# A change to a kernel

A Trainium2 kernel in Tile. Each change is traced through the code before it is run; then its result is given, and at the end why.

## The inputs

From the reference program:

~~~python
D_MODEL = 1024
BATCH = 1
SEQ = 512
DEPTH = 1
PLE_DIM = 256
CONV_WIDTH = 1024
CONV_K = 3
N_HEADS = 4
QK_DIM = 1024
V_DIM = 2048
DK = QK_DIM // N_HEADS
DV = V_DIM // N_HEADS
CHUNK = 64
EPS = 1e-6
SPLIT_SIZES = (CONV_WIDTH, CONV_WIDTH, CONV_WIDTH, CONV_WIDTH,
               QK_DIM, QK_DIM, V_DIM, V_DIM, V_DIM, N_HEADS, N_HEADS,
               D_MODEL, D_MODEL)
N_IN = sum(SPLIT_SIZES)
SPLIT_POINTS = tuple(int(s) for s in np.cumsum(SPLIT_SIZES)[:-1])
kernel_name = "hybrid_shortconv_mlstm_gated_merge"
_drawn_inputs = setup_inputs
def setup_inputs(seed: int = 0) -> dict:
    key = jax.random.key(seed)
    ks = jax.random.split(key, 16)
    nrm = jax.random.normal
    f32 = jnp.float32
    x = nrm(ks[0], (BATCH, SEQ, D_MODEL), f32)
    p = nrm(ks[1], (DEPTH, BATCH, SEQ, PLE_DIM), f32)
    g_mix = 1.0 + 0.02 * nrm(ks[2], (DEPTH, D_MODEL), f32)
    w_in = nrm(ks[3], (DEPTH, D_MODEL, N_IN), f32) * D_MODEL ** -0.5
    conv_w = nrm(ks[4], (DEPTH, CONV_K, CONV_WIDTH), f32) * CONV_K ** -0.5
    conv_b = 0.02 * nrm(ks[5], (DEPTH, CONV_WIDTH), f32)
    w_a_out = nrm(ks[6], (DEPTH, CONV_WIDTH, D_MODEL), f32) * CONV_WIDTH ** -0.5
    gb_noise = 0.1 * nrm(ks[7], (DEPTH, 2 * N_HEADS), f32)
    f_offset = jnp.concatenate([jnp.zeros((N_HEADS,), f32), jnp.linspace(3.0, 6.0, N_HEADS, dtype=f32)])
    b_gates = gb_noise + f_offset
    g_head = 1.0 + 0.02 * nrm(ks[8], (DEPTH, V_DIM), f32)
    w_b_out = nrm(ks[9], (DEPTH, V_DIM, D_MODEL), f32) * V_DIM ** -0.5
    w_o = nrm(ks[10], (DEPTH, D_MODEL, D_MODEL), f32) * D_MODEL ** -0.5
    g_ple = 1.0 + 0.02 * nrm(ks[11], (DEPTH, D_MODEL), f32)
    w_ple_gate = nrm(ks[12], (DEPTH, D_MODEL, D_MODEL), f32) * D_MODEL ** -0.5
    w_ple = nrm(ks[13], (DEPTH, PLE_DIM, D_MODEL), f32) * PLE_DIM ** -0.5
    g_final = 1.0 + 0.02 * nrm(ks[14], (D_MODEL,), f32)
    return {"x": x, "p": p, "g_mix": g_mix, "w_in": w_in, "conv_w": conv_w,
            "conv_b": conv_b, "w_a_out": w_a_out, "b_gates": b_gates,
            "g_head": g_head, "w_b_out": w_b_out, "w_o": w_o, "g_ple": g_ple,
            "w_ple_gate": w_ple_gate, "w_ple": w_ple, "g_final": g_final}
def setup_inputs(seed=0):
    import zlib
    import numpy as np
    out = dict(_drawn_inputs(seed))
    spreads = {}
    factors = {'g_mix': 4.185,
     'conv_b': 44.696,
     'g_head': 64.0,
     'g_ple': 64.0,
     'g_final': 8.251,
     'p': 8.0,
     'w_ple_gate': 8.0,
     'w_ple': 8.0}
    for name, (base, spread) in spreads.items():
        noise = np.random.default_rng([zlib.crc32(name.encode()), seed]).standard_normal(out[name].shape)
        drawn = base * np.exp(spread * noise) if base else spread * noise
        out[name] = __import__('jax').numpy.asarray(drawn.astype(out[name].dtype))
    for name, factor in factors.items():
        out[name] = (out[name] * factor).astype(out[name].dtype)
    return out
~~~

## The kernel

This version passes the check below. Parts that the changes do not touch are left out, as marked.

~~~python
from collections import deque
from contextlib import ExitStack
import concourse.bass as bass
import concourse.tile as tile
from concourse import mybir
from concourse.masks import make_identity
from concourse._compat import with_exitstack
F32 = mybir.dt.float32
F32R = mybir.dt.float32r
AF = mybir.ActivationFunctionType
ALU = mybir.AluOpType
P = 128
S = 512
NT = S // P
D = 1024
KT = D // P
PLE = 256
NH = 4
DK = 256
DV = 512
EPS = 1e-6
NEG = -1e30
XA, BA, CA, ZA = 0, 1024, 2048, 3072
Q, K, V, O, ZB = 4096, 5120, 6144, 8192, 10240
IG, GA, GB = 12288, 12296, 13320
HC = 4
HH = HC // 2
CW = 512
NRAW = 4
@with_exitstack
def hybrid_block(ctx, tc, x, p, g_mix, w_in, conv_w, conv_b, w_a_out, b_gates, g_head,
# ... lines 32 to 34 left out
    ET = mybir.EngineType
    ctx.enter_context(tc.manual_schedule(engines={ET.PE, ET.Activation, ET.DVE, ET.Pool}))
    const = ctx.enter_context(tc.tile_pool(name="const", bufs=1))
    wraw = ctx.enter_context(tc.tile_pool(name="wraw", bufs=NRAW))
    wsplit = ctx.enter_context(tc.tile_pool(name="wsplit", bufs=2))
    ps_mm = ctx.enter_context(tc.tile_pool(name="ps_mm", bufs=4, space=bass.MemoryType.PSUM))
    ps_x = ctx.enter_context(tc.tile_pool(name="ps_x", bufs=4, space=bass.MemoryType.PSUM))
    dram = ctx.enter_context(tc.tile_pool(name="dram", bufs=1, space=bass.MemoryType.DRAM))
    def open_pool(name, bufs=1, **kw):
        c = tc.tile_pool(name=name, bufs=bufs, reuse_waits="tile", **kw)
        return c, c.__enter__()
    def close(*cs):
        for c in cs:
            c.__exit__(None, None, None)
# ... lines 49 to 55 left out
    H2 = S // 2
    def chunk(view, k0, pieces):
        got, pos = [], 0
        for c, n in pieces:
            got.append((view[:, k0:k0 + HC, c:c + n], slice(0, HC), slice(pos, pos + n)))
            pos += n
        chunks.append(got)
        return len(chunks) - 1
    def block(view, pieces, halves=(0, HC)):
        for k0 in halves:
            operands.append((chunk(view, k0, pieces), []))
    def pair(view, p1, p2, on_dve=0):
        where = ((p1, 0), (p1, HC), (p2, HC), (p2, 0)) if on_dve == 2 else ((p1, 0), (p1, HC), (p2, 0), (p2, HC))
        b11, b21, b12, b22 = (chunk(view, k, p) for p, k in where)
        if on_dve == 2:
            b12, b22 = b22, b12
        e2, e3 = (dve if on_dve >= n else None for n in (2, 1))
        t3 = [(b12, b22, e3)]
        operands.extend([(b11, [(b11, b12, None)]), (b21, [] if e3 else t3), (b11, [(b11, b22, e2)]),
                         (b22, t3 if e3 else []), (b11, [(b11, b21, e2)]), (b12, []), (b11, [])])
# ... lines 76 to 108 left out
    for i, (r, add) in enumerate(operands):
        last_use[r] = i
        for to, c, eng in add:
# ... lines 112 to 115 left out
    raws, splits, pieces, active, fresh = {}, {}, deque(), [], []
    def load_raw(between=None):
        i = state["raw"]
        state["raw"] += 1
        raws[i] = spare[i] if i in spare else wraw.tile([P, HC, CW], F32, name=f"wraw{i}", tag="wraw")
        for src, ks, cs in chunks[i]:
            nc.sync.dma_start(raws[i][:, ks, cs], src)
            if between:
                between = between()
        if i in begun:
            active.append(begin_sum(i))
    def add_chunk(to, c, ks):
        for src, _, cs in chunks[c]:
            nc.gpsimd.dma_start(raws[to][:, ks, cs], src[:, ks, :], accum_op=ALU.add)
    def begin_sum(i):
        yield
        yield
        for h in range(2):
            add_chunk(i, begun[i], slice(HH * h, HH * h + HH))
    def load_free():
        while state["raw"] < len(chunks):
            i = state["raw"]
            if (spare[i] is None) if i in spare else (sum(c not in spare for c in raws) >= NRAW):
                break
            load_raw()
    def split_tiles(i, h):
        parts = [wsplit.tile([P, HH, CW], F32R, name=f"w{u}{i}{h}", tag=f"w{u}{h}", align_bytes=256)
                 for u in ("hi", "lo")]
        splits.setdefault(i, []).append(parts)
        return raws[operands[i][0]][:, HH * h:HH * h + HH, :], *parts
    def split_half(i, h, e_lo=None):
        t, hi, lo = split_tiles(i, h)
        act.activation(hi, t, AF.Copy)
        (e_lo or dve).tensor_tensor(lo, t, hi.bitcast(F32), ALU.subtract)
        ks = slice(HH * h, HH * h + HH)
        for to, c, eng in operands[i][1]:
            if eng is not None:
                eng.tensor_tensor(raws[to][:, ks, :], raws[to][:, ks, :], raws[c][:, ks, :], ALU.add)
            else:
                add_chunk(to, c, ks)
        if h == 1:
            done(i)
    def done(i):
        for c in [c for c in raws if last_use[c] == i]:
            del raws[c]
        load_free()
    def queue_split():
        i = state["split"]
        if i < len(operands):
            state["split"] = i + 1
            pieces.extend((i, h) for h in range(2))
    def next_operand(follow=True):
        i = state["use"]
        state["use"] += 1
        while pieces:
            split_half(*pieces.popleft())
        if follow:
            queue_split()
        got = splits.pop(i)
        return [[got[kt // HH][u][:, kt % HH, :] for kt in range(HC)] for u in range(2)]
    def tick():
        new = [g for g in fresh if not next(g, True)]
        fresh.clear()
        if pieces:
            split_half(*pieces.popleft())
        active[:] = [g for g in active if not next(g, True)] + new
    def step(*some):
        tick()
        fresh.extend(g for g in some if g is not None)
    def drain():
        while active or fresh:
            tick()
    def mm3(ps, a, b, first, last, **kw):
        pe.matmul(ps, lhsT=a[0], rhs=b[0], start=first, stop=False, **kw)
        pe.matmul(ps, lhsT=a[0], rhs=b[1], start=False, stop=False, **kw)
        pe.matmul(ps, lhsT=a[1], rhs=b[0], start=False, stop=last, **kw)
    def cut(hi, lo, src, scale=None):
        if scale is None:
            act.activation(hi, src, AF.Copy)
            dve.tensor_tensor(lo, src, hi.bitcast(F32), ALU.subtract)
        else:
            act.activation(hi, src, AF.Copy, scale=scale)
            dve.scalar_tensor_tensor(lo, src, scale, hi.bitcast(F32), ALU.mult, ALU.subtract)
    def newton(e, a, r):
        dve.tensor_tensor(e, a, r, ALU.mult)
        dve.tensor_tensor(e, e, r, ALU.mult)
        dve.tensor_scalar(e, e, -0.5, 1.5, ALU.mult, ALU.add)
    ident = const.tile([P, P], F32, name="ident")
    make_identity(nc, ident)
    cmask = const.tile([P, P], F32, name="cmask")
# ... lines 206 to 208 left out
    mhalf = const.tile([P, NT], F32, name="mhalf")
    pool.memset(mhalf, -0.5)
    ones = const.tile([P, 1], F32, name="ones")
    dve.memset(ones, 1.0)
    nmr = const.tile([64, S], F32R, name="nmr", align_bytes=256)
    pool.memset(nmr.bitcast(F32), 0.0)
    sel = const.tile([64, NH, P], F32R, name="sel", align_bytes=256)
    pool.memset(sel.bitcast(F32), 0.0)
    ple_d = dram.tile([P, NT, D], F32, name="ple_d")
    yt_d = [dram.tile([P, 2, HC, H2], F32, name=f"yt_d{h}") for h in range(NH)]
    qk_d = {h: dram.tile([P, 4, S], F32, name=f"qk_d{h}") for h in (1, 3)}
    sg_d = [dram.tile([P, NT, CW], F32, name=f"sg_d{g}") for g in range(4)]
    z_d = {h: dram.tile([P, NT, DV], F32, name=f"z_d{h}") for h in (1, 3)}
    hn_ctx, hnp = open_pool("hn", side="right")
    hn_hi = hnp.tile([P, KT, S], F32R, name="hn_hi", align_bytes=256)
    hn_lo = hnp.tile([P, KT, S], F32R, name="hn_lo", align_bytes=256)
    hn = (hn_hi, hn_lo)
    hs_ctx, hsp = open_pool("hs", side="right")
    hs = {i: [hsp.tile([P, HC, H2], F32R, name=f"hs{i}{u}", align_bytes=256) for u in range(2)] for i in (1, 0, 3, 2)}
    tp_ctx, tp = open_pool("temps")
    def temp(tag, name=None, dt=F32):
        return tp.tile([P, S], dt, name=name or tag, tag=tag, bufs={"c": 3}.get(tag, 2))
    order = ["ma", "mb"]
    def bank(m, tag=None):
        return ps_mm.tile([P, S], F32, name="mm", tag=tag or order[m // 2], bufs=2)
    def block_fm(post=None):
        pss = [None] * 4
        for c in range(2):
            w = next_operand()
            for m in range(4):
                if c == 0:
                    pss[m] = bank(m)
                for kt in range(HC):
                    mm3(pss[m], [u[kt][:, m * P:(m + 1) * P] for u in w], [u[:, c * HC + kt, :] for u in hn],
                        c == 0 and kt == 0, c == 1 and kt == HC - 1)
                step(post(m, pss[m]) if c == 1 else None)
    def block_tm(lhs, post):
        pss = [None] * NT
        for c, (parts, k0) in enumerate(lhs):
            w = next_operand()
            for t in range(NT):
                if c == 0:
                    pss[t] = bank(t)
                for kt in range(HC):
                    mm3(pss[t], [u[:, k0 + kt, t * P:(t + 1) * P] for u in parts], [u[kt] for u in w],
                        c == 0 and kt == 0, c == len(lhs) - 1 and kt == HC - 1)
                step(post(t, pss[t]) if c == len(lhs) - 1 else None)
    def strassen(lhs, sink, fm=False, groups=1, place=None, at_once=False):
        acc, bb, cc, sn, sv = ([None, None] for _ in range(5))
        def product(j, banks, tag, task):
            for g in range(groups):
                w = next_operand()
                x = lhs[j * groups + g]
                for i in range(2):
# ... lines 263 to 273 left out
                    step(task(i) if g == groups - 1 else None)
        def snap(to, i, tag, src, scale):
            to[i] = temp(tag)
            act.activation(to[i], src, AF.Copy, scale=scale)
        def out(u, v, op, n, t):
            c = place(n, t) if place else temp("c")
            dve.tensor_tensor(c, u, v, op)
            return c
        def t1(i):
            snap(sn, i, "s", acc[i], 1.0)
            yield
        def t2(i):
            c = out(sn[i], bb[i], ALU.add, 0, i)
            yield
            yield from sink(0, i, c)
        def t3(i):
            snap(sv, i, "v", cc[i], 1.0)
            yield
        def t5(i):
            snap(sn, i, "s", acc[i], -1.0)
            c = out(sn[i], cc[i], ALU.subtract, 1, i)
            yield
            yield from sink(1, i, c)
        def t6(i):
            snap(sn, i, "s", acc[i], -1.0)
            c = out(sn[i], sv[i], ALU.subtract, 1, 2 + i)
            if not at_once:
                yield
            yield from sink(1, 2 + i, c)
# ... lines 303 to 311 left out
    def sink_conv(c, u, v, ya, ct):
# ... lines 313 to 316 left out
        def taps(f):
            to = v[:, part[f]]
            dve.tensor_scalar(to, u[:, f, 2:], w[f][2], None, ALU.mult)
            for j in range(2):
                dve.scalar_tensor_tensor(to, u[:, f, j:j + H2], w[f][j], to, ALU.mult, ALU.add)
        def put(src, h):
            if not ya:
                ya.extend(hp.tile([P, KT, S], F32R, name=f"ya{i}", tag=t, align_bytes=256) for i, t in enumerate(("qk", "vv")))
            to = [t[:, c:c + 2, h * H2:(h + 1) * H2] for t in ya]
            src = src.rearrange("p (f s) -> p f s", f=2)
            act.activation(to[0], src, AF.Copy)
            yield
            dve.tensor_tensor(to[1], src, to[0].bitcast(F32), ALU.subtract)
        def split(t):
            return t.rearrange("p (f s) -> p f s", f=2)
        def first(i, src):
            if i == 0:
                held["x"] = src
                return
            dve.memset(u[:, :, :2], 0.0)
            dve.tensor_tensor(u[:, :, 2:], split(held["x"]), split(src), ALU.mult)
            for f in range(2):
                yield
                taps(f)
        def second(i, src):
            if i == 0:
                for f in range(2):
                    dve.scalar_tensor_tensor(v[:, part[f]], v[:, part[f]], b[f], src[:, part[f]], ALU.add, ALU.mult)
                return
            z = temp("e", "cz")
            act.activation(z, src, AF.Sigmoid)
            dve.tensor_tensor(v, v, src, ALU.mult)
            yield
            dve.tensor_tensor(v, v, z, ALU.mult)
            yield
            yield from put(v, 0)
        def third(i, src):
            if i == 0:
                held["b"] = src
                return
            z = temp("e", "cz")
            act.activation(z, src, AF.Sigmoid)
            g = held["g"] = ct[0]
            dve.tensor_tensor(g, held["b"], src, ALU.mult)
            yield
            dve.tensor_tensor(g, g, z, ALU.mult)
        def fourth(i, src):
            if i == 0:
                held["x"] = ct[1]
                act.activation(held["x"], src, AF.Copy)
                yield
                return
            dve.tensor_copy(u[:, :, :2], u[:, :, H2:])
            dve.tensor_tensor(u[:, :, 2:], split(held["x"]), split(src), ALU.mult)
            g = held["g"]
# ... lines 372 to 377 left out
            yield
            yield from put(g, 1)
        def sink(n, t, src):
            yield from ((first, fourth), (second, third))[n][t // 2](t % 2, src)
        return sink
    start_ctx, sp = open_pool("start")
    pin = sp.tile([P, NT, PLE], F32, name="pin", tag="hsf0", align_bytes=256)
# ... lines 385 to 388 left out
    raws[0] = wraw.tile([P, HC, CW], F32, name="wraw0", tag="wraw")
    def load_ple(n):
        for src, ks, cs in chunks[0][2 * n:2 * n + 2]:
            nc.sync.dma_start(raws[0][:, ks, cs], src)
# ... lines 393 to 395 left out
    def keep_warm(n):
        for _ in range(n):
            pe.matmul(warm, lhsT=hn_lo[:, 0, :P], rhs=hn_lo[:, 0, :], start=True, stop=True)
    keep_warm(6)
    pT = [sp.tile([P, 2, S], F32R, name=f"pT{i}", tag="pT" if i else "hsf1", align_bytes=256) for i in range(2)]
    wg = sp.tile([P, KT, P], F32R, name="wg", align_bytes=256)
    prow = sp.tile([64, P], F32, name="prow")
    wg_raw = sp.tile([P, KT, 2 * NH], F32, name="wg_raw")
    bg = sp.tile([NH, 2], F32, name="bg")
    ss = sp.tile([P, NT], F32, name="ss")
    tmp = [sp.tile([P, NT], F32, name=f"rtmp{i}") for i in range(3)]
    ples = [temp(u, f"ple{i}") for i, u in enumerate("cccessvv")]
    xin = sp.tile([P, NT, D], F32, name="xin", tag="xin")
    hnf = sp.tile([P, KT, S], F32, name="hnf")
    sq = hnf[:, 0:2, :].rearrange("p k s -> p (k s)")
    x_v = x[0].rearrange("(t p) d -> p t d", p=P)
    for i in range(2):
# ... lines 413 to 416 left out
    load_raw()
    nc.gpsimd.dma_start(prow[0:8, :], g_mix[0].rearrange("(c p) -> c p", p=P))
    nc.gpsimd.dma_start(prow[8:32, :], conv_w[0].rearrange("j (c p) -> (j c) p", p=P))
    nc.gpsimd.dma_start(prow[32:40, :], conv_b[0].rearrange("(c p) -> c p", p=P))
    nc.gpsimd.dma_start(prow[40:56, :], g_head[0].rearrange("(c p) -> c p", p=P))
    nc.gpsimd.dma_start(prow[56:64, :], g_ple[0].rearrange("(c p) -> c p", p=P))
    nc.gpsimd.dma_start(wg_raw, w_in_v[:, :, IG:IG + 2 * NH])
    nc.gpsimd.dma_start(bg, b_gates[0].rearrange("(g h) -> h g", g=2))
    prm = const.tile([P, 64], F32, name="prm")
    gm = prm[:, 0:8]
# ... lines 427 to 431 left out
    def turn_p(k):
        pt = bank(k)
        for t in range(NT):
            pe.transpose(pt[:, t * P:(t + 1) * P], pin[:, t, k * P:(k + 1) * P], ident)
        return pt
    def square_x(t):
        act.activation(sq, xin[:, t, :], AF.Square, accum_out=ss[:, t:t + 1])
    def power_x(t):
        dve.tensor_scalar(tmp[0][:, t:t + 1], ss[:, t:t + 1], 1.0 / D, EPS, ALU.mult, ALU.add)
        pool.tensor_tensor(tmp[1][:, t:t + 1], tmp[0][:, t:t + 1], mhalf[:, :1], ALU.pow)
    def scale_x(t):
        a, r, e = (u[:, t:t + 1] for u in tmp)
        dve.scalar_tensor_tensor(e, r, a, r, ALU.mult, ALU.mult)
        dve.tensor_scalar(e, e, -0.5, 1.5, ALU.mult, ALU.add)
        dve.tensor_scalar(xin[:, t, :], xin[:, t, :], r, e, ALU.mult, ALU.mult)
    def turn_x(k):
        pt = ps_x.tile([P, S], F32, name="pt", tag="x")
        for t in range(NT):
            pe.transpose(pt[:, t * P:(t + 1) * P], xin[:, t, k * P:(k + 1) * P], ident)
        cut(hn_hi[:, k, :], hn_lo[:, k, :], pt, gm[:, k:k + 1])
    def join_x(k):
        dve.tensor_tensor(hnf[:, k:k + 2, :], hn_hi[:, k:k + 2, :].bitcast(F32), hn_lo[:, k:k + 2, :].bitcast(F32), ALU.add)
    def keep_ple(t, n, ps, on_dve=False):
        u = ples[4 * n + t]
        if on_dve:
            dve.tensor_copy(u, ps)
        else:
            act.activation(u, ps, AF.Copy)
    for h in range(2):
        split_tiles(0, h)
    def split_quarter(q, e_lo):
        hi, lo = (u[:, q % HH, :] for u in splits[0][q // HH])
        raw = raws[0][:, q, :]
        act.activation(hi, raw, AF.Copy)
        e_lo.tensor_tensor(lo, raw, hi.bitcast(F32), ALU.subtract)
    def quarter(q):
        hi, lo = (u[:, q % HH, :] for u in splits[0][q // HH])
        return hi, lo, raws[0][:, q, :]
    def low(hi, lo, src):
        dve.tensor_tensor(lo, src, hi.bitcast(F32), ALU.subtract)
    ptp = turn_p(0)
    dve.tensor_copy(pT[0][:, 0, :], ptp)
    hi, lo, raw = quarter(0)
    act.activation(hi, raw, AF.Copy)
    low(pT[0][:, 0, :], pT[1][:, 0, :], ptp)
    low(hi, lo, raw)
# ... lines 478 to 489 left out
    def ple_part(ps, n, k, t):
        mm3(ps, [u[:, k, t * P:(t + 1) * P] for u in pT], [whi[2 * n + k], wlo[2 * n + k]], k == 0, k == 1)
    pss = [ps_x.tile([P, S], F32, name="mmp", tag="x") for t in range(NT)]
    for i, (a, b) in enumerate(((pT[0], whi), (pT[1], whi), (pT[0], wlo))):
        for t in range(NT):
            pe.matmul(pss[t], lhsT=a[:, 0, t * P:(t + 1) * P], rhs=b[0], start=i == 0, stop=False)
    for t in range(NT):
        ple_part(pss[t], 0, 1, t)
    power_x(0)
    keep_ple(0, 0, pss[0], True)
    power_x(1)
    for hi, lo, raw in quarters:
        act.activation(hi, raw, AF.Copy)
        low(hi, lo, raw)
    keep_ple(1, 0, pss[1])
# ... lines 505 to 516 left out
    pt = ps_x.tile([P, S], F32, name="pt", tag="x")
# ... lines 518 to 530 left out
        src = wg_raw[:, :, g * NH:(g + 1) * NH]
# ... lines 532 to 536 left out
    for n in range(2):
        for t in range(NT):
            nc.sync.dma_start(ple_d[:, t, n * CW:(n + 1) * CW], ples[4 * n + t])
    load_free()
    pss = [bank(m) for m in range(4)]
# ... lines 542 to 544 left out
    for h in range(2):
        for m in range(4):
            for kt in range(HH):
                mm3(pss[m], [u[:, kt, m * P:(m + 1) * P] for u in w[h]], [u[:, h * HH + kt, :] for u in hn],
                    h == 0 and kt == 0, False)
            if h == 0:
                turn_x(HC + m)
# ... lines 552 to 555 left out
    def left():
        a11, a12 = (hnf[:, c * HC:(c + 1) * HC, :H2] for c in range(2))
        a21, a22 = (hnf[:, c * HC:(c + 1) * HC, H2:] for c in range(2))
        hsf = [sp.tile([P, HC, H2], F32, name=f"hsf{i}", tag=f"hsf{i}", align_bytes=256) for i in range(2)]
        yield
# ... lines 561 to 566 left out
        low = None
        for i, src, scale in ((0, hsf[0], 1.0), (3, a12, 1.0), (1, hsf[1], -1.0), (2, a21, 1.0)):
            act.activation(hs[i][0], src, AF.Copy, scale=scale)
            if low:
                dve.scalar_tensor_tensor(*low)
            low = (hs[i][1], src, scale, hs[i][0].bitcast(F32), ALU.mult, ALU.subtract)
            yield
        dve.scalar_tensor_tensor(*low)
    hq = [[u[:, c * HC:(c + 1) * HC, v * H2:(v + 1) * H2] for u in hn] for c, v in ((0, 0), (1, 0), (1, 1))]
    hn_lhs = [hq[0], hq[1], hs[0], hs[3], hs[1], hs[2], hq[2]]
    def keep_qk(m, ps, wait=None):
        u = temp("eevv"[m], "qk_s")
        act.activation(u, ps, AF.Copy)
        if wait is None:
            nc.gpsimd.dma_start(qk_d[1][:, m, :], u)
        else:
            wait.append(u)
        yield
    rows = sp.tile([NH, 8, S], F32, name="rows", tag="xin")
    li, lf, la, u1, off, bcf, ul0f, mxf = (rows[:, i, :] for i in range(8))
    bc, ul0, mx, lfv = (u.rearrange("h (t l) -> h t l", l=P) for u in (bcf, ul0f, mxf, lf))
    PAIR = {(j, t): t * (t + 1) // 2 + j for t in range(NT) for j in range(t + 1)}
    ul = rows[:, 2:5, :].rearrange("h a b -> h (a b)").rearrange("h (n s) -> h n s", s=P)
    mrow = lf
    carry = const.tile([NH, NT], F32, name="carry")
    def gate_rows():
# ... lines 593 to 598 left out
        act.activation(la, lf, AF.Abs)
        act.activation(la, la, AF.Exp, scale=-1.0)
        yield
        dve.tensor_scalar(u1, la, 1.0, None, ALU.add)
# ... lines 603 to 612 left out
        yield
        act.activation(ul[:, 0, :], ul0[:, 0, :], AF.Copy)
        for t in range(1, NT):
            n0, n1 = PAIR[(0, t - 1)], PAIR[(0, t)]
            act.activation(ul[:, n1:n1 + t, :], ul[:, n0:n0 + t, :], AF.Identity, bias=bc[:, t - 1, P - 1:P])
            act.activation(ul[:, n1 + t, :], ul0[:, t, :], AF.Copy)
        for t in range(NT):
            if t == 0:
# ... lines 621 to 625 left out
            if t % 2:
                yield
        act.activation(nmr[0:NH], mxf, AF.Copy, scale=-1.0)
        dve.scalar_tensor_tensor(mrow, mxf, -1.0, bcf, ALU.mult, ALU.subtract)
        yield
        ptc = ps_x.tile([P, S], F32, name="ptc", tag="x")
# ... lines 632 to 636 left out
        yield
        act.activation(colsb, ptc[:, :56], AF.Copy)
    colsb = const.tile([P, 56], F32, name="colsb")
    enm = const.tile([P, NT, NH], F32, name="enm")
    cols = const.tile([P, 8, NT], F32, name="cols")
    w = next_operand()
    psg = ps_x.tile([P, S], F32, name="psg", tag="x")
    for k in range(KT):
        pe.matmul(psg, lhsT=wg[:, k, :], rhs=hn_hi[:, k, :], start=k == 0, stop=False)
        pe.matmul(psg, lhsT=wg[:, k, :], rhs=hn_lo[:, k, :], start=False, stop=k == KT - 1)
    active.append(gate_rows())
    active.append(left())
    for m in range(4):
        for kt in range(HC):
            mm3(pss[m], [u[kt][:, m * P:(m + 1) * P] for u in w], [u[:, HC + kt, :] for u in hn],
                False, kt == HC - 1)
        step(keep_qk(m, pss[m]))
    def sink_gate(g):
        def sink(n, t, src):
            sg = temp("e", "sg") if n == 0 and t > 1 else src
            act.activation(sg, src, AF.Sigmoid)
            nc.scalar.dma_start(sg_d[g + n][:, t, :], sg)
            yield
        return sink
    qk_0 = []
    block_fm(lambda m, ps: keep_qk(m, ps, qk_0))
    drain()
    close(start_ctx)
    POFF = [0, 512, 896, 1152]
    T0 = [0, 128, 256, 384]
    def ptile(u, j, t):
        a = POFF[j] + (t - j) * P
        return u[:, a:a + P]
    def turn(h, y):
        yc = hp.tile([P, 2, 2, HC, H2], F32, name="yc", tag="vv", align_bytes=256)[:, 0]
        pts = {}
        for i in range(3):
            for v in range(2 * i - 2, 2 * i) if i else ():
                act.activation(yc[:, :, v, :], pts[v].rearrange("p (h s) -> p h s", h=2), AF.Copy,
                               scale=gh[:, 4 * h + v:4 * h + v + 1])
            for v in range(2 * i, 2 * i + 2) if i < 2 else ():
                pts[v] = ps_x.tile([P, S], F32, name="pty", tag="x")
                for t in range(NT):
                    pe.transpose(pts[v][:, t * P:(t + 1) * P], y[:, t, v * P:(v + 1) * P], ident)
            if i < 2:
                yield
        nc.gpsimd.dma_start(yt_d[h], yc)
    def qk_tile():
        both = hp.tile([P, 2, 4, S], F32R, name="qk", tag="qk", align_bytes=256)
        return [both[:, i] for i in range(2)]
    def recut(h, qk):
        for _ in range(7):
            yield
        raw = hp.tile([P, 2, 4, S], F32, name="qk_raw", tag="vv", align_bytes=256)[:, 0]
# ... lines 691 to 700 left out
    def scores(h, qk, pr, pp, done):
# ... lines 702 to 709 left out
        pnb = ps_x.tile([P, S], F32, name="pnb", tag="x")
        pe.matmul(pnb, lhsT=sel[:, h, :], rhs=nmr, start=True, stop=True)
        yield
        negb = hq2.tile([P, S], F32, name="negb")
        act.activation(negb, pnb, AF.Copy)
        negd = hq2.tile([P, NT, P], F32, name="negd")
        dve.tensor_tensor(negd, negb.rearrange("p (t l) -> p t l", l=P),
# ... lines 717 to 720 left out
        for k in range(NT + 3):
            if k < NT:
                t0 = min(T0[k], 256)
                sc[k] = ps_x.tile([P, S], F32, name="sc", tag="x")
                for d in range(2):
                    mm3(sc[k][:, t0:S], [u[:, 2 + d, k * P:(k + 1) * P] for u in qk],
                        [u[:, d, t0:S] for u in qk], d == 0, d == 1)
                e[k] = temp("e")
                for t in range(k, NT):
                    c = 4 * PAIR[(k, t)] + h
                    src = negd[:, t, :] if t == k else negb[:, t * P:(t + 1) * P]
                    act.activation(e[k][:, t * P:(t + 1) * P], src, AF.Exp, bias=colsb[:, c:c + 1])
            sl = {j: slice(POFF[j], POFF[j] + S - T0[j]) for j in range(k - 3, k) if 0 <= j < NT}
            if k - 2 in sl:
                act.activation(pr[0][:, sl[k - 2]], pp[:, sl[k - 2]], AF.Copy)
            if k - 3 in sl:
                dve.tensor_tensor(pr[1][:, sl[k - 3]], pp[:, sl[k - 3]], pr[0][:, sl[k - 3]].bitcast(F32), ALU.subtract)
            if k - 1 in sl:
                j = k - 1
                dve.scalar_tensor_tensor(pp[:, sl[j]], sc[j][:, T0[j]:], DK ** -0.5, e[j][:, T0[j]:], ALU.mult, ALU.mult)
            if k - 3 in sl and k - 3 > 0:
                pool.tensor_tensor(pp[:, T0[k - 3]:S], pp[:, T0[k - 3]:S], pp[:, sl[k - 3]], ALU.add)
            yield
            if k == NT:
                done()
    def head(h, qk):
        vv = []
        def sink_qk(n, t, src):
            fs, ps = slice(2 * (t % 2), 2 * (t % 2) + 2), slice(t // 2 * H2, (t // 2 + 1) * H2)
            src = src.rearrange("p (f s) -> p f s", f=2)
            if n == 1:
                nc.gpsimd.dma_start(qk_d[h + 1][:, fs, ps], src)
                return
            if not qk:
                qk.extend(qk_tile())
            cut(*[u[:, fs, ps] for u in qk], src)
            yield
        if h == 2:
            strassen(hn_lhs, sink_qk, True)
        pr = [hq2.tile([P, 1280], F32R, name=f"pr{i}", align_bytes=256) for i in range(2)]
        pp = hq2.tile([P, 1280], F32, name="pp")
        gt = []
        def sink_vo(n, t, src):
            if n == 0:
                if not vv:
                    both = hp.tile([P, 2, NT, DV], F32R, name="vv", tag="vv", align_bytes=256)
                    vv.extend(both[:, i] for i in range(2))
                act.activation(vv[0][:, t, :], src, AF.Copy)
                if t < 2:
                    yield
                dve.tensor_tensor(vv[1][:, t, :], src, vv[0][:, t, :].bitcast(F32), ALU.subtract)
            elif h % 2:
                so = temp("e", "so")
                act.activation(so, src, AF.Sigmoid)
                dve.tensor_tensor(gt[0][:, t, :], gt[0][:, t, :], so, ALU.mult)
# ... lines 776 to 778 left out
        def scored():
            both = hp.tile([P, 2, NT, DV], F32, name="gty", tag="qk", align_bytes=256)
            gt.extend(both[:, i] for i in range(2))
            if h % 2:
                nc.gpsimd.dma_start(gt[0], z_d[h])
        active.append(scores(h, qk, pr, pp, scored))
        strassen(hn_lhs, sink_vo)
        gt, y = gt
        den, dabs, inv, hss, hr, *htmp = (cols[:, i, :] for i in range(8))
        def denominators(psd):
            dve.tensor_copy(den, psd[:, :NT])
            dve.scalar_tensor_tensor(dabs, den, -1.0, den, ALU.mult, ALU.max)
            dve.tensor_tensor(dabs, dabs, enm[:, :, h], ALU.max)
            dve.reciprocal(inv, dabs)
            yield
        def weighted_sum(t, ps):
            dve.tensor_scalar(y[:, t, :], ps, inv[:, t:t + 1], None, ALU.mult)
            junk = temp("e", "junk")
            act.activation(junk, y[:, t, :], AF.Square, accum_out=hss[:, t:t + 1])
            yield
        late = []
        for t in range(NT):
            ps = ps_x.tile([P, S], F32, name="pv", tag="x")
            for j in range(t + 1):
                mm3(ps, [ptile(u, j, t) for u in pr], [u[:, j, :] for u in vv], j == 0, j == t)
            if t == 1:
                psd = ps_x.tile([P, S], F32, name="psd", tag="x")
                for i in range(NT):
                    pe.matmul(psd[:, i:i + 1], lhsT=pp[:, i * P:(i + 1) * P], rhs=ones, start=True, stop=True)
            late.append(weighted_sum(t, ps))
            if t == 0:
                step()
# ... lines 811 to 813 left out
        def norm(t):
            dve.scalar_tensor_tensor(y[:, t, :], y[:, t, :], hr[:, t:t + 1], gt[:, t, :], ALU.mult, ALU.mult)
        def rsqrt():
            a, r, e = htmp
            dve.tensor_scalar(a, hss, 1.0 / DV, EPS, ALU.mult, ALU.add)
            pool.tensor_tensor(r, a, mhalf, ALU.pow)
            yield
            newton(e, a, r)
            dve.tensor_tensor(hr, r, e, ALU.mult)
            for t in range(NT) if h % 2 else ():
                norm(t)
                if t == 1:
                    yield
        def sink_z(n, t, src):
            sz = temp("e", "sz")
            act.activation(sz, src, AF.Sigmoid)
            if n == 1:
                dve.tensor_tensor(src, sz, src, ALU.mult)
                nc.gpsimd.dma_start(z_d[h + 1][:, t, :], src)
                yield
                return
            dve.tensor_tensor(sz, sz, src, ALU.mult)
            dve.tensor_tensor(gt[:, t, :], gt[:, t, :], sz, ALU.mult)
            yield
            norm(t)
            yield
        active.append(rsqrt())
        if h % 2 == 0:
            strassen(hn_lhs, sink_z)
        return y
    def finish(h, y, wait):
        for _ in range(wait):
            yield
        yield from turn(h, y)
    hp_ctx, hp = open_pool("heads")
    hq_ctx, hq2 = open_pool("scores")
    qks = [qk_tile()] + [[] for _ in range(3)]
    for h in range(NH):
        y = head(h, qks[h])
        active.append(finish(h, y, 2 + h % 2))
        if h % 2 == 0:
            active.append(recut(h + 1, qks[h + 1]))
            strassen(hn_lhs, sink_gate(h))
    close(hq_ctx)
    ya = []
    mp_ctx, mp = open_pool("merge")
    m = mp.tile([P, NT, D], F32, name="m", tag="m")
    cv_ctx, cvp = open_pool("conv")
    cu = cvp.tile([P, 2, H2 + 2], F32, name="cu")
    cv = cvp.tile([P, S], F32, name="cv")
    ct = [m[:, 2 + i, CW:] for i in range(2)]
    for c in range(0, KT, 2):
        strassen(hn_lhs, sink_conv(c, cu, cv, ya, ct), True)
    close(hs_ctx, hn_ctx)
    yf_ctx, yfp = open_pool("yf", side="right")
    wb_ctx, wbp = open_pool("wb", side="right")
    yf = {h: (wbp if h == 3 else yfp).tile([P, 2, HC, H2], F32, name=f"yf{h}", tag=f"yf{h}", align_bytes=256) for h in (0, 2, 1, 3)}
    for h in (0, 2, 1, 3):
        nc.gpsimd.dma_start(yf[h], yt_d[h])
    hsf = wbp.tile([P, 2, HC, H2], F32, name="yhs", tag="yhs", align_bytes=256)
    hsf = [hsf[:, g] for g in range(2)]
    units = {}
    def left_high(k):
        j, g = divmod(k, 2)
        a11, a21, a12, a22 = (yf[2 * g + r][:, v] for r, v in ((0, 0), (0, 1), (1, 0), (1, 1)))
        src = (a11, a12, hsf[g], a12, a11, a21, a22)[j]
        both = wbp.tile([P, 2, HC, H2], F32R, name=f"l{k}", tag=f"ring{k % 3}", align_bytes=256)
        units[k] = [both[:, u] for u in range(2)]
        scale = -1.0 if j == 4 else 1.0
        act.activation(units[k][0], src, AF.Copy, scale=scale)
        return lambda: dve.scalar_tensor_tensor(both[:, 1], src, scale, both[:, 0].bitcast(F32), ALU.mult, ALU.subtract)
    def left_first():
        for _ in range(5):
# ... lines 887 to 903 left out
    def left_heads():
        yield
        for k in range(3, 14):
# ... lines 907 to 909 left out
            low()
            made.append(k)
            if k == 5:
                spare[place_b12] = wbp.tile([P, HC, CW], F32, name="wraws", tag="yhs", align_bytes=256)
# ... lines 914 to 919 left out
    def load_gate(to):
        if todo:
            n, t = todo.popleft()
            nc.gpsimd.dma_start(to, sg_d[n][:, t, :])
            sgb.append(to)
    def gate_conv(n):
        sga = [temp(u, "sga") for u in "sscc"]
        for t in range(NT):
            nc.sync.dma_start(sga[t], sg_d[2 + n][:, t, :])
        def post(t, ps):
            dve.tensor_tensor(m[:, t, n * CW:(n + 1) * CW], sga[t], ps, ALU.mult)
            yield
        return post
    active.append(left_first())
    block_tm([(ya, 0), (ya, HC)], gate_conv(0))
    close(cv_ctx)
    sg_ctx, sgp = open_pool("gates")
    for i in range(4):
        load_gate(temp("e", "sgb") if i > 1 else sgp.tile([P, S], F32, name=f"sgx{i}"))
    block_tm([(ya, 0), (ya, HC)], gate_conv(1))
    la, lb = (hp.tile([P, 2, 2, HC, H2], F32R, name=f"l{u}", tag=t, align_bytes=256) for u, t in (("a", "qk"), ("b", "vv")))
    o_a11, o_s1, o_s2, o_a12 = ([u[:, i, v] for v in range(2)] for u in (la, lb) for i in range(2))
    o_a22 = []
    f21, f1 = (yf[0][:, v] for v in range(2))
    f22 = yf[1][:, 0]
    f11 = []
    def quarter_turned(h, n):
        pts = [ps_x.tile([P, S], F32, name="pth", tag="x") for _ in range(2)]
        for i in range(HC):
            for t in range(2):
                k = n * HC + i
                pe.transpose(pts[i // 2][:, (i % 2) * H2 + t * P:(i % 2) * H2 + (t + 1) * P],
                             m[:, 2 * h + t, k * P:(k + 1) * P], ident)
        return [(slice(2 * i, 2 * i + 2), pts[i].rearrange("p (f s) -> p f s", f=2)) for i in range(2)]
    def cut_quarter(to, q):
        for ks, pt in q:
            cut(*[u[:, ks, :] for u in to], pt)
    made = []
    def keep_quarter(to, q):
        for ks, pt in q:
            act.activation(to[:, ks, :], pt, AF.Copy)
    def lefts_1():
        assert len(made) == 14 or max(made) >= 11
        q = quarter_turned(0, 1)
        yield
        keep_quarter(f21, q)
        q = quarter_turned(0, 0)
        yield
        keep_quarter(f22, q)
        dve.tensor_tensor(f1, f22, f21, ALU.subtract)
        yield
        cut(*o_s1, f1)
    def lefts_2():
        q = quarter_turned(1, 1)
        yield
        cut_quarter(o_a11, q)
        for ks, pt in q:
            f11.append((ks, temp("c", "f11")))
            act.activation(f11[-1][1].rearrange("p (f s) -> p f s", f=2), pt, AF.Copy)
    def lefts_3():
        for ks, f in f11:
            dve.tensor_tensor(f1[:, ks, :], f1[:, ks, :], f.rearrange("p (f s) -> p f s", f=2), ALU.add)
        act.activation(o_s2[0], f1, AF.Copy, scale=-1.0)
        yield
        q = quarter_turned(1, 0)
        yield
        cut_quarter(o_a12, q)
        yield
        dve.scalar_tensor_tensor(o_s2[1], f1, -1.0, o_s2[0].bitcast(F32), ALU.mult, ALU.subtract)
        for ks, pt in q:
            dve.tensor_tensor(f1[:, ks, :], f1[:, ks, :], pt, ALU.subtract)
        yield
        act.activation(o_s4[0], f1, AF.Copy)
        yield
        dve.tensor_tensor(o_s4[1], f1, o_s4[0].bitcast(F32), ALU.subtract)
        for ks, f in f11:
            dve.tensor_tensor(f21[:, ks, :], f.rearrange("p (f s) -> p f s", f=2), f21[:, ks, :], ALU.subtract)
        act.activation(o_s3[0], f21, AF.Copy)
        yield
        dve.tensor_tensor(o_s3[1], f21, o_s3[0].bitcast(F32), ALU.subtract)
        u = yfp.tile([P, 2, HC, H2], F32R, name="lc", tag="yf2", align_bytes=256)
        o_a22.extend(u[:, v] for v in range(2))
        act.activation(o_a22[0], f22, AF.Copy)
        yield
        dve.tensor_tensor(o_a22[1], f22, o_a22[0].bitcast(F32), ALU.subtract)
    def sink_heads(n, t, src):
        sg = sgb.popleft()
        mc = m[:, t, n * CW:(n + 1) * CW]
        dve.tensor_tensor(sg, sg, src, ALU.mult)
        dve.tensor_tensor(mc, mc, sg, ALU.add)
        yield
        if n == 1 and t % 2:
            active.append((lefts_1, lefts_2)[t // 2]())
        yield
        load_gate(sg)
    active.append(left_heads())
    strassen(units, sink_heads, groups=2, at_once=True)
    close(wb_ctx, sg_ctx)
    ep_ctx, ep = open_pool("end")
    wo_ctx, wop = open_pool("wo", side="right")
    ls = wop.tile([P, 2, 2, HC, H2], F32R, name="ls", align_bytes=256)
    o_s4, o_s3 = ([ls[:, i, v] for v in range(2)] for i in range(2))
    xr = ep.tile([P, NT, D], F32, name="xr")
    xs = [xr[:, (t + 2) % NT, :] for t in range(NT)]
    gfin = ep.tile([P, D], F32, name="gfin")
    ess = ep.tile([P, NT, 2], F32, name="ess")
    etot = ep.tile([P, NT], F32, name="etot")
    er = ep.tile([P, NT], F32, name="er")
    etmp = [ep.tile([P, NT], F32, name=f"etmp{i}") for i in range(3)]
    half = [slice(0, CW), slice(CW, D)]
    ple = {}
    def load_x(h, n):
        for t in range(2 * h, 2 * h + 2):
            nc.gpsimd.dma_start(xs[t][:, half[n]], x[0, t * P:(t + 1) * P, half[n]])
    def load_ends():
        u = mp.tile([P, NT, D], F32, name="ple", tag="m")
        for t in (2, 3, 0, 1):
            nc.sync.dma_start(u[:, t, :], ple_d[:, t, :])
            ple[t] = u[:, t, :]
        nc.sync.dma_start(gfin, g_final.partition_broadcast(P))
    h2 = {}
    def turn_to(h, n):
        if h not in h2:
            u = hp.tile([P, 2, KT, H2], F32R, name="h2", tag=("vv", "qk")[h], align_bytes=256)
            h2[h] = [u[:, v] for v in range(2)]
        pts = [ps_x.tile([P, S], F32, name="ptk", tag="x") for _ in range(2)]
        at = [pts[i % 2][:, i // 2 * H2:(i // 2 + 1) * H2] for i in range(HC)]
        for i in range(HC):
            for t in range(2):
                k = n * HC + i
                pe.transpose(at[i][:, t * P:(t + 1) * P], xs[2 * h + t][:, k * P:(k + 1) * P], ident)
        yield
        for i in range(HC):
            k = n * HC + i
            cut(h2[h][0][:, k, :], h2[h][1][:, k, :], at[i], gp[:, k:k + 1])
    load_x(1, 1)
    load_x(0, 0)
    active.append(lefts_3())
    acc, bb, cc = ([None, None] for _ in range(3))
    def residual(row, n, op, src, first, last):
        def post(i):
            t = 2 * (2 - row) + i
            sl = xs[t][:, half[n]]
            if first:
                act.activation(sl, src[i], AF.Copy, scale=-1.0 if op == ALU.subtract else 1.0)
                yield
                nc.gpsimd.dma_start(sl, x[0, t * P:(t + 1) * P, half[n]], accum_op=ALU.add)
                return
            dve.tensor_tensor(sl, sl, src[i], op)
            if last:
                sq = temp("c", "esq")
                act.activation(sq, sl, AF.Square, accum_out=ess[:, t, n:n + 1])
            yield
            if last and i == 1:
                yield from turn_to(2 - row, n)
        return post
    for left, banks, tag, row, n, op, first, last in (
            (o_a11, acc, order[0], 1, 0, ALU.add, True, False),
            (o_s1, cc, order[1], 2, 1, ALU.subtract, True, False),
            (o_a12, bb, "x", 1, 0, ALU.add, False, True),
            (o_s2, acc, None, 1, 1, ALU.subtract, False, False),
            (o_s4, cc, None, 1, 1, ALU.subtract, False, True),
            (o_s3, acc, None, 2, 1, ALU.subtract, False, True),
            (o_a22, acc, None, 2, 0, ALU.add, False, True)):
        w = next_operand()
        post = residual(row, n, op, banks, first, last)
        for i in range(2):
            if tag:
                banks[i] = ps_x.tile([P, S], F32, name="mmb", tag="x") if tag == "x" else bank(i, tag)
            for kt in range(HC):
                mm3(banks[i], [u[:, kt, i * P:(i + 1) * P] for u in left], [u[kt] for u in w],
                    bool(tag) and kt == 0, kt == HC - 1, skip_group_check=not tag)
            step(post(i))
    load_ends()
    def norm_scale():
        yield
        a, r, e = etmp
        dve.tensor_tensor(etot, ess[:, :, 0], ess[:, :, 1], ALU.add)
        dve.tensor_scalar(a, etot, 1.0 / D, EPS, ALU.mult, ALU.add)
        pool.tensor_tensor(r, a, mhalf, ALU.pow)
        yield
        newton(e, a, r)
        dve.tensor_tensor(er, r, e, ALU.mult)
    active.append(norm_scale())
    fss = ep.tile([P, NT, 4], F32, name="fss")
    xg = ep.tile([P, NT, CW], F32, name="xg")
    def gated(ps, t, c):
        sl = xs[t][:, c]
        g = temp("e")[:, :c.stop - c.start]
        act.activation(g, ps, AF.Sigmoid, scale=er[:, t:t + 1])
        dve.tensor_tensor(g, g, ple[t][:, c], ALU.mult)
        dve.tensor_tensor(sl, sl, g, ALU.add)
    def squares(t, c, i):
        act.activation(temp("c")[:, :c.stop - c.start], xs[t][:, c], AF.Square, accum_out=fss[:, t, i:i + 1])
    def gate_embedding(t, ps):
        gated(ps, t, half[0])
        yield
        squares(t, half[0], 0)
        pool.tensor_tensor(xg[:, t, :], xs[t][:, half[0]], gfin[:, half[0]], ALU.mult)
    def lhs_x(t, k):
        return [u[:, k, t % 2 * P:(t % 2 + 1) * P] for u in h2[t // 2]]
    pss = [None] * NT
    w = {}
    for c, ts in ((0, (2, 3)), (1, (2, 3)), (1, (0, 1)), (0, (0, 1))):
        if c not in w:
            w[c] = next_operand(len(w) == 0)
        begin = pss[ts[0]] is None
        for t in ts:
            if begin:
                pss[t] = bank(t)
            for kt in range(HC):
                mm3(pss[t], lhs_x(t, c * HC + kt), [u[kt] for u in w[c]], begin and kt == 0, not begin and kt == HC - 1)
            if (c, t) == (1, 1):
                queue_split()
            step(None if begin else gate_embedding(t, pss[t]))
    base = ep.tile([P, NT], F32, name="base")
    wl = []
    def last_part(t, cs, a, b, ps):
        for c in cs:
            if c == len(wl):
                wl.append(next_operand())
            for kt in range(HC):
                mm3(ps[:, :b - a], lhs_x(t, c * HC + kt), [u[kt][:, a:b] for u in wl[c]], c == 0 and kt == 0, c == 1 and kt == HC - 1)
            tick()
    fs = ep.tile([P, NT], F32, name="fs")
    def power(t, i):
        a, r, _ = (u[:, t:t + 1] for u in etmp)
        dve.tensor_scalar(a, fss[:, t, i:i + 1], 1.0 / D, base[:, t:t + 1], ALU.mult, ALU.add)
        pool.tensor_tensor(r, a, mhalf[:, :1], ALU.pow)
    def final_scale(t):
        a, r, e = (u[:, t:t + 1] for u in etmp)
        dve.scalar_tensor_tensor(e, r, a, r, ALU.mult, ALU.mult)
        dve.tensor_scalar(e, e, -0.5, 1.5, ALU.mult, ALU.add)
        dve.tensor_tensor(fs[:, t:t + 1], r, e, ALU.mult)
    def final(t, n, on_act=False):
        y = temp("sv"[n], "y")
        f = fs[:, t:t + 1]
        if n:
            dve.scalar_tensor_tensor(y, xs[t][:, half[1]], f, gfin[:, half[1]], ALU.mult, ALU.mult)
        elif on_act:
            act.activation(y, xg[:, t, :], AF.Copy, scale=f)
        else:
            dve.tensor_scalar(y, xg[:, t, :], f, None, ALU.mult)
        (nc.scalar if on_act else nc.sync).dma_start(out[0, t * P:(t + 1) * P, half[n]], y)
    pss = [bank(t) for t in range(NT)]
    for t in range(2):
        last_part(t, [0], 0, CW, pss[t])
    drain()
    for t in range(3):
        last_part(t, [1] if t < 2 else [0, 1], 0, CW, pss[t])
    psl = ps_x.tile([P, S], F32, name="mml", tag="x")
    last_part(3, [0, 1], 0, CW // 2, pss[3])
    last_part(3, [0, 1], CW // 2, CW, psl)
    dve.tensor_scalar(base, fss[:, :, 0], 1.0 / D, EPS, ALU.mult, ALU.add)
    q = [slice(CW, CW + CW // 2), slice(CW + CW // 2, D)]
    gated(pss[0], 0, half[1])
    squares(0, half[1], 1)
    power(0, 1)
    gated(pss[1], 1, half[1])
    squares(1, half[1], 1)
    power(1, 1)
    final_scale(0)
# ... lines 1182 to 1184 left out
    for n in range(2):
        final(1, n)
    gated(pss[2], 2, half[1])
    squares(2, half[1], 1)
    power(2, 1)
    gated(pss[3][:, :CW // 2], 3, q[0])
    squares(3, q[0], 1)
    final_scale(2)
    final(2, 1)
    gated(psl[:, :CW // 2], 3, q[1])
    final(2, 0, True)
    squares(3, q[1], 2)
    dve.tensor_scalar(base[:, 3:4], fss[:, 3, 1:2], 1.0 / D, base[:, 3:4], ALU.mult, ALU.add)
    power(3, 2)
    final_scale(3)
    final(3, 0, True)
    final(3, 1)
    close(ep_ctx, mp_ctx, hp_ctx, tp_ctx, wo_ctx, yf_ctx)
_INS = ["x", "p", "g_mix", "w_in", "conv_w", "conv_b", "w_a_out", "b_gates", "g_head",
        "w_b_out", "w_o", "g_ple", "w_ple_gate", "w_ple", "g_final"]
def kernel(**inputs):
    import numpy as np
    import concourse.bacc as bacc
    from concourse.bass_utils import run_bass_kernel_spmd as run
    nc = bacc.Bacc("TRN2", target_bir_lowering=False, num_devices=1)
    arrays, args = {}, []
    for name in _INS:
        a = np.ascontiguousarray(inputs[name])
        arrays[f"in_{name}"] = a
        args.append(nc.dram_tensor(f"in_{name}", a.shape, mybir.dt.from_np(a.dtype), kind="ExternalInput").ap())
    args.append(nc.dram_tensor("out_0", (1, S, D), F32, kind="ExternalOutput").ap())
    with tile.TileContext(nc) as tc:
        hybrid_block(tc, *args)
    r = run(nc, [arrays], core_ids=[0])
    return r.results[0]["out_0"]
~~~

## The check

Each version is built for the chip and then run in the instruction-level simulator with its race detector on. The run must end, and the outputs must be finite and agree with the reference within bounds. A version can fail by a data race, a semaphore race, a deadlock, NaN or inf, wrong values, a read of memory that it has not written, or a refusal by the build. The simulator fills memory that was never written with NaN and refuses most reads of bytes that still belong to an earlier tile. Tile gives a tile its slot at its first write; tiles of one tag take their slots in the order in which the code first writes them, while other ready work may be reordered; a deadlock over slots is found when the kernel is built.

## Change 1, to the kernel above

~~~diff
--- before.py
+++ after.py
@@ -1017,7 +1017,7 @@
     close(wb_ctx, sg_ctx)
     ep_ctx, ep = open_pool("end")
     wo_ctx, wop = open_pool("wo", side="right")
-    ls = wop.tile([P, 2, 2, HC, H2], F32R, name="ls", align_bytes=256)
+    ls = wop.tile([P, 2, 2, HC, H2], F32R, name="ls", tag="ls", align_bytes=256)
     o_s4, o_s3 = ([ls[:, i, v] for v in range(2)] for i in range(2))
     xr = ep.tile([P, NT, D], F32, name="xr")
     xs = [xr[:, (t + 2) % NT, :] for t in range(NT)]
@@ -1028,11 +1028,13 @@
     etmp = [ep.tile([P, NT], F32, name=f"etmp{i}") for i in range(3)]
     half = [slice(0, CW), slice(CW, D)]
     ple = {}
-    def load_x(h, n):
-        for t in range(2 * h, 2 * h + 2):
-            nc.gpsimd.dma_start(xs[t][:, half[n]], x[0, t * P:(t + 1) * P, half[n]])
+    def load_x():
+        for n, h in ((0, 1), (1, 0), (1, 1), (0, 0)):
+            for t in range(2 * h, 2 * h + 2):
+                nc.gpsimd.dma_start(xs[t][:, half[n]], x[0, t * P:(t + 1) * P, half[n]])
+            yield
     def load_ends():
-        u = mp.tile([P, NT, D], F32, name="ple", tag="m")
+        u = wop.tile([P, NT, D], F32, name="ple", tag="ls", align_bytes=256)
         for t in (2, 3, 0, 1):
             nc.sync.dma_start(u[:, t, :], ple_d[:, t, :])
             ple[t] = u[:, t, :]
@@ -1052,37 +1054,34 @@
         for i in range(HC):
             k = n * HC + i
             cut(h2[h][0][:, k, :], h2[h][1][:, k, :], at[i], gp[:, k:k + 1])
-    load_x(1, 1)
-    load_x(0, 0)
+    ends = load_x()
+    next(ends)
+    active.append(ends)
     active.append(lefts_3())
     acc, bb, cc = ([None, None] for _ in range(3))
-    def residual(row, n, op, src, first, last):
+    def residual(row, n, op, src, last):
         def post(i):
             t = 2 * (2 - row) + i
             sl = xs[t][:, half[n]]
-            if first:
-                act.activation(sl, src[i], AF.Copy, scale=-1.0 if op == ALU.subtract else 1.0)
+            dve.tensor_tensor(sl, sl, src[i], op)
+            yield
+            if last:
+                turned = turn_to(2 - row, n) if i else iter(())
+                next(turned, None)
+                act.activation(temp("c", "esq"), sl, AF.Square, accum_out=ess[:, t, n:n + 1])
                 yield
-                nc.gpsimd.dma_start(sl, x[0, t * P:(t + 1) * P, half[n]], accum_op=ALU.add)
-                return
-            dve.tensor_tensor(sl, sl, src[i], op)
-            if last:
-                sq = temp("c", "esq")
-                act.activation(sq, sl, AF.Square, accum_out=ess[:, t, n:n + 1])
-            yield
-            if last and i == 1:
-                yield from turn_to(2 - row, n)
+                yield from turned
         return post
-    for left, banks, tag, row, n, op, first, last in (
-            (o_a11, acc, order[0], 1, 0, ALU.add, True, False),
-            (o_s1, cc, order[1], 2, 1, ALU.subtract, True, False),
-            (o_a12, bb, "x", 1, 0, ALU.add, False, True),
-            (o_s2, acc, None, 1, 1, ALU.subtract, False, False),
-            (o_s4, cc, None, 1, 1, ALU.subtract, False, True),
-            (o_s3, acc, None, 2, 1, ALU.subtract, False, True),
-            (o_a22, acc, None, 2, 0, ALU.add, False, True)):
+    for left, banks, tag, row, n, op, last in (
+            (o_a11, acc, order[0], 1, 0, ALU.add, False),
+            (o_s1, cc, order[1], 2, 1, ALU.subtract, False),
+            (o_a12, bb, "x", 1, 0, ALU.add, True),
+            (o_s2, acc, None, 1, 1, ALU.subtract, False),
+            (o_s4, cc, None, 1, 1, ALU.subtract, True),
+            (o_s3, acc, None, 2, 1, ALU.subtract, True),
+            (o_a22, acc, None, 2, 0, ALU.add, True)):
         w = next_operand()
-        post = residual(row, n, op, banks, first, last)
+        post = residual(row, n, op, banks, last)
         for i in range(2):
             if tag:
                 banks[i] = ps_x.tile([P, S], F32, name="mmb", tag="x") if tag == "x" else bank(i, tag)
@@ -1093,6 +1092,7 @@
     load_ends()
     def norm_scale():
         yield
+        yield
         a, r, e = etmp
         dve.tensor_tensor(etot, ess[:, :, 0], ess[:, :, 1], ALU.add)
         dve.tensor_scalar(a, etot, 1.0 / D, EPS, ALU.mult, ALU.add)
@@ -1102,7 +1102,7 @@
         dve.tensor_tensor(er, r, e, ALU.mult)
     active.append(norm_scale())
     fss = ep.tile([P, NT, 4], F32, name="fss")
-    xg = ep.tile([P, NT, CW], F32, name="xg")
+    xg = mp.tile([P, NT, D], F32, name="xg", tag="m")[:, :, half[0]]
     def gated(ps, t, c):
         sl = xs[t][:, c]
         g = temp("e")[:, :c.stop - c.start]
~~~

### Trace

1. The diff, hunk by hunk.
- `ls` gets `tag="ls"` in `wop`.
- `load_x` becomes a generator: four plain DMA pairs into `xs[t]`, one yield after each.
- `load_ends` puts `ple` in `wop` under tag "ls" instead of `mp` tag "m".
- `ends` is advanced once, then appended to `active` ahead of `lefts_3`.
- `residual` loses `first`, the negated copy and the accumulating DMA. It now combines on DVE, yields, then does transposes, Square into `ess`, a yield, and the cuts.
- The product table loses one column.
- `norm_scale` gains a second leading `yield`.
- `xg` moves from `ep` to `mp` tag "m", a half view.

2. Tag "ls". `ls` is 2·2·4·256·4 = 16384 bytes a partition; `ple` is 4·1024·4 = 16384. Is `ls` still needed when `ple` first writes? Its last readers are the matmuls with `o_s3`, the sixth product. `load_ends()` follows the seventh product in the code, so the DMA takes the slot after those readers, and the wait is on work already issued. `ple` lives until the final `gated` calls, and `wo_ctx` closes on the last line. Closed.

3. Tag "m". `xg` is [P, NT, D], the same size as `m`, and only columns 0 to 511 are written and read. The last printed readers of `m` are the transposes of `quarter_turned(1, 0)` in `lefts_3`, issued during the first products. The first write of `xg` comes in `gate_embedding`, much later. The Pool multiply has SBUF operands only, so it is legal. Closed.

4. The loads of x. `next(ends)` issues n=0, t=2,3. Number the ticks of the seven products 1 to 14, two per product. Tick 1 issues n=1, t=0,1; tick 2 issues n=1, t=2,3; tick 3 issues n=0, t=0,1; tick 4 ends the generator. Does any combine come before its load? Product 1 (row 1, n=0) has its `post(0)` started in tick 2, on t=2, half 0: loaded before tick 1. Product 2 (row 2, n=1) starts in tick 4, on t=0, half 1: loaded in tick 1. Product 4 (row 1, n=1) starts in tick 8: loaded in tick 2. Product 7 touches half 0 of t=0,1: loaded in tick 3. Closed by program order plus Tile's dependency on each DMA.

5. The combine `dve.tensor_tensor(sl, sl, src[i], op)` has one SBUF and one PSUM input. The Trainium skill's PSUM page allows VectorE at most one tensor input from PSUM, so it is legal. In value, x ± src equals the old ±src + x. `acc` is read between products: product 1's `post(1)` runs in tick 3, while product 4, which next writes `acc[1]`, comes later in the code. For products 6 and 7, `post(0)` of product 6 runs in tick 12 and product 7 writes `acc[0]` after it; `post(1)` runs in tick 13, before the matmuls into `acc[1]`. Closed.

6. Transposes. For `i == 1`, the second segment runs `next(turned, None)`, one tick after that tile's combine; tile i=0 was combined a tick earlier still. Product 3's `post(1)` combines in tick 7, transposes in tick 8, cuts in tick 9. `h2[1]` takes tag "qk", whose `la` was last read by product 2. `h2[0]` takes "vv", whose `lb` was last read by product 4, with its first cut after product 6. The "c" slots: `f11` holds two of three, and `lefts_3` reads them last in its sixth segment, tick 6; the `esq` tiles now come from tick 7 on. Closed.

7. Is `ess` complete before `norm_scale` sums it? After tick 14, `fresh` holds product 7's `post(1)`, and `active` ends with its `post(0)`, then `norm_scale`. Count the following ticks from 1 again.
- Tick 1: `post(1)` combines; `post(0)` squares `ess[:, 0, 0]`; `norm_scale` reaches its first yield. `active` is then [..., `post(0)`, `norm_scale`, `post(1)`].
- Tick 2: `norm_scale` reaches its new second yield; `post(1)` transposes and squares `ess[:, 1, 0]`.
- Tick 3: `norm_scale` forms `etot`, `a` and the power; `post(1)` cuts.
- Tick 4: `norm_scale` runs `newton` and writes `er`.
So the added yield does put the sum after the last square. This part closes, but `er` moved from tick 3 to tick 4.

8. Who reads `er` first? The loop runs `((0, (2, 3)), (1, (2, 3)), ...)`. Pair (0, t=2) calls `step(None)`: tick 1. (0, t=3): tick 2. (1, t=2) calls `step(gate_embedding(2, ...))`: tick 3, then the generator enters `fresh`. (1, t=3) calls `step(...)`: tick 4. Neither `next_operand` nor `load_ends` calls `tick`, so no further advance is hidden there.

9. Inside tick 4 the order is `new = [g for g in fresh if not next(g, True)]` first, then a split, then `active[:] = [g for g in active if not next(g, True)] + new`. `gate_embedding(2)` begins with `gated(ps, t, half[0])` and no yield before it, so `act.activation(g, ps, AF.Sigmoid, scale=er[:, t:t + 1])` is emitted with t=2. Only after that does `norm_scale` emit `dve.tensor_tensor(er, r, e, ALU.mult)`.

10. Does another line write `er` earlier? `er = ep.tile([P, NT], F32, name="er")` is the only tile of that name, and the product in `norm_scale` is its only writer in the printed code; the omitted regions before it precede the declaration, and the one after it follows these reads. Could scheduling repair the order? Dependencies come from the order of tracing: a read traced first yields at most a write-after-read edge, holding the DVE write behind the Sigmoid. PE, ACT, DVE and Pool are also under `manual_schedule`. The read therefore meets a tile with no written bytes on every schedule. `gate_embedding(3)` runs in tick 5 and would be fine; t=2 is enough.

11. Weighing. Space, tags, loads, PSUM reads and transposes close. One fault is certain: with the second `yield`, the first gate reads `er[:, 2:3]` one statement order ahead of its only write. The forecast is a read of never-written memory at the Sigmoid of t=2.

Verdict before the run: it reads memory that it has not written, or goes out of bounds (chance of passing: 4 in 100).

### Result

The version read memory that it had not written, or went out of bounds.

~~~text
RuntimeError: Attempt to read data for sbuf tensor er_7128 (id: 940) accessed memory that's potentially conflicting with
  - wraws_6678 (line 913, id: 870)
~~~

## Trying a fix

Steps 7 to 10 found this fault: `er_7128` is the unwritten `er` read by the first gate, and `wraws_6678` is an earlier tile on those bytes. The repair tried here writes `er` by tick 3 and keeps the sum after post(1)'s tick 2 Square.

~~~diff
--- before.py
+++ after.py
@@ -1098,5 +1098,4 @@
         dve.tensor_scalar(a, etot, 1.0 / D, EPS, ALU.mult, ALU.add)
         pool.tensor_tensor(r, a, mhalf, ALU.pow)
-        yield
         newton(e, a, r)
         dve.tensor_tensor(er, r, e, ALU.mult)
~~~

Without the inner `yield`, tick 3 emits the sum, the power, `newton` and the write of `er`; `gate_embedding(2)` first reads it in tick 4. The two leading yields stay, so `ess` is complete after tick 2. DVE now waits on Pool's power inside one segment, but that power needs only earlier work, so no cycle arises. No tile is added. What remains is a second fault in the new sharing of tags "ls" and "m", which the count finds sound. Chance of passing: 90 in 100.

The patched version passed the check.

The run confirms that `er` now precedes its first read and that `ess` is complete when summed; no later fault showed in the shared tags or the loads of x. It ran in the simulator, not on a chip. The patch cures the fault and keeps the whole change; the inner `yield` that it removes was already in the kernel before the change. It gives up the tick between Pool's power and `newton`, so the cuts of `post(1)` in tick 3 now stand behind `newton` on DVE.

## Why change 1 failed

The deciding rule comes from the code: dependencies follow emission order, and `tick` advances `fresh` before `active`, so a read emitted there has no producer in an `active` generator of the same tick. In the passing kernel a single leading `yield` put `er` in tick 3, and that was enough for the sum because `post` emitted its Square in the same segment as its combine. A chip would be harmed (not run): t=2 would be gated with stale bytes as its scale.

The trace in hindsight. The forecast was right, and for the real cause. Steps 7 to 9 decided it, and they hold. The recounts agree: seven products give ticks 1 to 14, the x loads after `next(ends)` fall in ticks 1, 2 and 3, `f11` is last read in tick 6 and `esq` starts in tick 7. The failing result bears out step 10, that no omitted line writes `er` earlier. The closures on tags and PSUM reads rest on printed lines, and the patched version, which keeps those lines, passed.

To carry over. When a `yield` is added to a generator that produces data for code outside it, count the ticks to its final write and to the first consumer, and within an equal tick check whether `fresh` or `active` is advanced first.
